# Two-layer RWKV, retention and spatial-gating mixer with feed-forward blocks

A Trainium2 kernel in Tile, and a series of changes to it. Each change is traced through the code, then its result is given.

Each of the `L` = 2 layers runs `mixer` (RWKV, retention and a spatial gating unit merged through tanh gates), then `wout`, then `ffn_up` and either `ffn_down` or, in the final layer, `last`, which uses weight sums prepared by `sums`. Operands are split into `hi` and `lo` F32R tiles, and `mm3` adds three TensorE products into a tile in PSUM. Weights arrive as units: `load` brings a raw tile in, mostly through the `wr` slots, on the sync queue, and `part` splits it on Scalar and Vector a few units ahead of use, following the recorded plan. SBUF tiles come from shared tags: "u" for general tiles, "r" for a second ring, "a" for the `NFP` = 39 slots of each layer's `ff` pool, and `wr`, `wh`, `wl` with three slots each. Semaphores follow from the tracked reads and writes, a tile gets its slot at its first write in the tag's code order, and chosen instructions are pinned to program order.

## The inputs

The reference program's inputs, by name, type and shape:

~~~text
x: float32 [1, 512, 1024]
norm1_g: float32 [2, 1024]
w_in: float32 [2, 1024, 7424]
rw_mu: float32 [2, 1792]
rw_w0: float32 [2, 512]
rw_w_up: float32 [2, 64, 512]
rw_a0: float32 [2, 512]
rw_a_up: float32 [2, 64, 512]
rw_g_up: float32 [2, 128, 512]
rw_k_k: float32 [2, 512]
rw_k_a: float32 [2, 512]
rw_r_k: float32 [2, 8, 64]
rw_lnx_g: float32 [2, 8, 64]
rw_lnx_b: float32 [2, 8, 64]
sg_ln_g: float32 [2, 512]
sg_ln_b: float32 [2, 512]
sg_w_s: float32 [2, 4, 128, 128]
sg_b: float32 [2, 4, 128]
w_branch: float32 [2, 3, 512, 1024]
w_out: float32 [2, 1024, 1024]
norm2_g: float32 [2, 1024]
ffn_w_up: float32 [2, 1024, 5632]
ffn_conv_w: float32 [2, 3, 5632]
ffn_conv_b: float32 [2, 5632]
ffn_w_down: float32 [2, 2816, 1024]
final_g: float32 [1024]
~~~

## The kernel

This version passes the check below. Parts that the changes do not touch are left out, as marked.

~~~python
import math
from contextlib import ExitStack, nullcontext, suppress
import numpy as np
import concourse.bass as bass
from concourse import mybir
F32 = mybir.dt.float32
F32R = mybir.dt.float32r
AF = mybir.ActivationFunctionType
ALU = mybir.AluOpType
AX = mybir.AxisListType
ADD, SUB, MUL, POW, MAX = ALU.add, ALU.subtract, ALU.mult, ALU.pow, ALU.max
L = 2
D = 1024
S = 512
NC = 4
NFF = 22
DFF = 2816
RWC, RETC, SGC = 1792, 1536, 1024
NU, NR, NFP = 31, 16, 39
FIRST = (12, 4, 0, 8)
FILL = (36, 2, 1)
KEPT = 6
SEQ = "0 H 0 S 0 U S U S 0 S 0 0 S 2 2 Y 0 0 2 1 2 1 2 1 2 1 2 1 2 1 1 1"
NRAW = 3
RING = 4096
AHEAD = {None: 2, "p": 4, "r": 3, "f": 3, "u": 5, "q": 4}
DEEP = 6
EXP_HALF = math.exp(-0.5)
PC = {}
# ... lines 30 to 34 left out
NPC = _o
CC = {}
# ... lines 37 to 40 left out
NCC = _o
class Emit:
    def __init__(self, ctx, tc, a, plan=None):
# ... lines 44 to 47 left out
        tp = lambda n, b, **k: ctx.enter_context(tc.tile_pool(name=n, bufs=b, **k))
# ... lines 49 to 57 left out
        self.cnt = 0
    def nm(self, s):
        self.cnt += 1
        return f"{s}_{self.cnt}"
    def u(self, shape=(128, 512), dt=F32, n="u"):
        return self.up.tile(list(shape), dt, name=self.nm(n), tag="u")
    def acc(self, shape=(128, 512)):
        return self.pa.tile(list(shape), F32, name=self.nm("acc"), tag="acc")
    def sm(self, shape=(128, 512)):
        return self.ps.tile(list(shape), F32, name=self.nm("sm"), tag="sm")
    def small(self, shape, n="s", bufs=None):
        kw = {} if bufs is None else {"bufs": bufs}
        return self.sp.tile(list(shape), F32, name=self.nm(n), tag=n, **kw)
    def rw(self, shape, n, bufs):
        return self.rwp.tile(list(shape), F32, name=self.nm(n), tag=n, bufs=bufs)
    def r(self, shape=(128, 512), dt=F32, n="r"):
        return self.rg.tile(list(shape), dt, name=self.nm(n), tag="r")
    def unit(self, name, l, i, c0, n=512):
        at = len(self.used)
        self.used.append((name, l, i, c0, n, self.pool))
        if self.plan is None:
            self.load(self.used[at])
            self.part(self.used[at])
            return self.parts.pop()
        assert self.plan[at] == self.used[at]
        done = 0
        while self.npart < len(self.plan):
            u = self.plan[self.npart]
            if u[5] == "p" and done > 1 and self.npart > at:
                break
            done += 1
            if self.npart > at and (self.npart - at > AHEAD[u[5]] or u[5] == "f" and self.fp is None):
                break
            while self.nraw < len(self.plan) and self.nraw < self.npart + (DEEP if self.plan[self.nraw][5] == "q" else NRAW):
                self.load(self.plan[self.nraw])
            self.part(u)
        return self.parts.pop(0)
    def kept(self, i):
        if self.keep:
            self.tc.keep_in_program_order(i)
    def load(self, u):
        name, l, i, c0, n, _ = u
        raw = self.u(n="wr") if u[5] == "q" and self.nraw % 2 else self.wp.tile([128, 512], F32, name=self.nm("wr"), tag="wr", bufs=NRAW)
        src = self.tsum[(l, *i)] if name == "tsum" else self.a[name][l, i]
        with self.tc.high_priority():
            self.kept(self.nc.sync.dma_start(raw[:, :n], src[:, c0:c0 + n]))
        self.raws.append(raw)
        self.nraw += 1
    def part(self, u):
        raw, n, pool = self.raws.pop(0), u[4], u[5]
        self.turn = (self.turn + 1) % 5 if pool in ("p", "q") else 4
        if pool is None or self.turn < 3:
            hi, lo = [self.wp.tile([128, 512], F32R, name=self.nm(t), tag=t, bufs=3) for t in ("wh", "wl")]
        else:
            hi, lo = [{"f": self.f, "r": self.r, "u": self.u, "p": self.u, "q": self.u}[pool](dt=F32R, n=t) for t in ("sh", "sl")]
        with self.tc.high_priority() if pool in (None, "p", "q") else nullcontext():
            self.kept(self.nc.scalar.copy(hi[:, :n], raw[:, :n]))
            self.kept(self.nc.vector.tensor_tensor(lo[:, :n], raw[:, :n], hi[:, :n], op=SUB))
        self.parts.append((hi, lo))
        self.npart += 1
    def split(self, src, al=None):
        al = al or self.u
        hi, lo = al(dt=F32R, n="hi"), al(dt=F32R, n="lo")
        self.nc.scalar.copy(hi, src)
        self.nc.vector.tensor_tensor(lo, src, hi, op=SUB)
        return hi, lo
    def mm3(self, ps, w, x, start, stop, **kw):
        (wh, wl), (xh, xl) = w, x
        def mm(*x, **y):
            i = self.nc.tensor.matmul(*x, **y, **kw)
            if self.pin:
                self.tc.keep_in_program_order(i)
        mm(ps, wh, xl, start=start, stop=False)
        mm(ps, wh, xh, start=False, stop=False)
        mm(ps, wl, xh, start=False, stop=stop)
    def matF(self, ps, w, xs):
        for _ in self.matFg(ps, w, xs):
            pass
    def matFg(self, ps, w, xs):
        K = len(xs)
        for k0 in range(0, K, 4):
            nk = min(4, K - k0)
            hi, lo = self.unit(*w[:3], w[3] + k0 * 128, nk * 128)
            for j in range(nk):
                k = k0 + j
                sl = slice(j * 128, j * 128 + 128)
                self.mm3(ps, (hi[:, sl], lo[:, sl]), xs[k], k == 0, k == K - 1)
            yield
    def colF(self, l, idx):
        ps = self.acc()
        self.matF(ps, ("wall", l, idx, 0), self.h)
        return ps
    def supK(self, l, idx):
        pss = [self.acc() for _ in range(NC)]
        for k in range(8):
            w = self.unit("wall", l, idx + k // 2, k % 2 * 512)
            xh, xl = self.h[k]
            for c in range(NC):
                cs = slice(c * 128, c * 128 + 128)
                self.mm3(pss[c], (xh[:, cs], xl[:, cs]), w, k == 0, k == 7)
            if k < 7:
                yield
        return pss
    def supT(self, l, idx):
        w = [self.unit("wall", l, idx + k // 2, k % 2 * 512) for k in range(8)]
        for c in range(NC):
            ps = self.acc()
            for k in range(8):
                (wh, wl), (xh, xl) = w[k], self.h[k]
                xh, xl = xh[:, c * 128:c * 128 + 128], xl[:, c * 128:c * 128 + 128]
                self.mm3(ps, (xh, xl), (wh, wl), k == 0, k == 7)
            yield c, ps
    def norm_z(self, st, xj, gname):
        g = self.p(gname, len(st["z"]))
        hi, lo = self.u(dt=F32R, n="hi"), self.u(dt=F32R, n="lo")
        self.kept(self.nc.scalar.activation(hi, xj, AF.Copy, scale=g))
        self.kept(self.nc.vector.scalar_tensor_tensor(lo, xj, g, hi, op0=MUL, op1=SUB))
        st["z"].append((hi, lo))
    def norm_sq(self, st, xj):
        sq = self.u(n="sq")
        self.kept(self.nc.scalar.activation(sq, xj, AF.Square))
        if st["acc"] is not None:
            self.kept(self.nc.vector.tensor_tensor(sq, st["acc"], sq, op=ADD))
        st["acc"] = sq
    def turned(self, o, T, t, q):
        self.nc.vector.transpose(T.rearrange("p (f j d) -> p j f d", j=4, d=32), t.rearrange("p (j f d) -> p j f d", j=4, d=32))
        d = self.trip(T, q)
        for f in range(4):
            q.dma_start(o[32 * f:32 * f + 32, :].rearrange("d (a x) -> d a x", a=4), d[:, f * 128:f * 128 + 128].rearrange("(a d) x -> d a x", d=32))
    def trip(self, t, q):
        d = self.dp.tile([128, 512], F32, name=self.nm("tr"))
        q.dma_start(d, t)
        return d
    def sums(self, l):
        P, V, po = self.nc.gpsimd, self.nc.vector, self.tc.keep_in_program_order
        for q in range(NFF // 2):
            b = [self.pp.tile([128, 512], F32, name=self.nm("pre"), tag="pre") for _ in range(4)]
            for i, t in enumerate(b):
                po(P.dma_start(t, self.a["wdt"][l - 1, 2 * q + i // 2][:, i % 2 * 512:i % 2 * 512 + 512]))
            yield
            for p, o, x, op in ((7, 3, 1, SUB), (5, 1, 0, SUB), (6, 0, 3, ADD), (4, 2, 0, SUB)):
                po(V.tensor_tensor(b[o], b[o], b[x], op=op))
                self.tsum[l, q, p] = self.dp.tile([128, 512], F32, name=self.nm("ts"))
                po(P.dma_start(self.tsum[l, q, p], b[o]))
                if p == 5:
                    yield
            yield
    def presum(self, l, ok=True):
        if ok and l == L - 1:
            next(self.sum, None)
    def norm_new(self):
        return {"z": [], "acc": None}
    def norm_stats(self, st):
        nc = self.nc
        pt = self.sm((128, 4))
        for c in range(NC):
            self.tc.keep_in_program_order(nc.tensor.matmul(pt[:, c:c + 1], st["acc"][:, c * 128:c * 128 + 128], self.c("ones")[:, 0:1], start=True, stop=True))
        ms = self.small((128, 4), "ms")
        nc.vector.tensor_scalar(ms, pt, 1.0 / D, 1e-6, op0=MUL, op1=ADD)
        self.rsT = self.small((128, 4), "rs")
        nc.gpsimd.tensor_tensor(self.rsT, ms, self.c("mhalf")[:, 0:4], op=POW)
    def norm_rows(self):
        pb = self.sm()
        for c in range(NC):
            self.tc.keep_in_program_order(self.nc.tensor.transpose(pb[:, c * 128:c * 128 + 128], self.rsT[:, c:c + 1].to_broadcast([128, 128]), self.c("ident")))
        self.rsF = self.small((128, 512), "rsF", bufs=1)
        self.nc.scalar.copy(self.rsF, pb)
    def norm_bcast(self, st, cols):
        nc, po = self.nc, self.tc.keep_in_program_order
# ... lines 227 to 231 left out
        nc.scalar.activation(rms, pb, AF.Sqrt, scale=1.0 / D, bias=self.c("eps"))
        self.rsF = self.small((128, 512), "rsF", bufs=1)
        for c in range(NC):
            cs = slice(c * 128, c * 128 + 128)
            nc.vector.reciprocal(self.rsF[:, cs], rms[:, cs])
        if cols:
            t = self.u((128, 4, 4, 32), n="rst")
# ... lines 239 to 242 left out
    def firstK(self, st):
        self.h, self.pin = st["z"], True
        pss = [self.acc() for _ in FIRST]
        for k in range(8):
# ... lines 247 to 250 left out
            hi, lo = self.unit("wk0", 0, k, 0)
            for i, ps in enumerate(pss):
                s = slice(i * 128, i * 128 + 128)
                self.mm3(ps, (hi[:, s], lo[:, s]), self.h[k], k == 0, k == 7)
        self.pin = False
        return pss
    def firstF(self, l, ids, st, at):
        self.h = st["z"]
        pss = [self.acc() for _ in ids]
        gs = [self.matFg(ps, ("wall", l, i, 0), self.h) for ps, i in zip(pss, ids)]
        self.pin = True
        for i, g in enumerate(gs + gs):
            if i == at:
                self.norm_bcast(st, l and ids[0] == 12)
            next(g)
        self.pin = False
        return pss
    def c(self, n):
        i = list(CC).index(n)
        end = list(CC.values())[i + 1] if i + 1 < len(CC) else NCC
        return self.con[:, CC[n]:end]
    def p(self, n, j):
        return self.pc[:, PC[n] + j:PC[n] + j + 1]
    def run(self):
        nc, tc, a, V = self.nc, self.tc, self.a, self.nc.vector
        self.con = self.cp.tile([128, NCC], F32, name="con")
        self.tsum = {}
        self.rst = self.cp.tile([128, 512], F32, name="rst")
        self.bonesR = self.cp.tile([128, 128], F32R, name="bonesR")
        self.ones = self.cp.tile([128, 128], F32R, name="ones")
        V.memset(self.rst, 1.0)
        wu = self.acc()
        for i in range(5):
            nc.tensor.matmul(wu[:, 0:256], self.rst[:, 0:128], self.rst[:, 256:512], start=True, stop=True)
        self.pc = self.sp.tile([128, 64], F32, name="g1", tag="g1", bufs=1)
# ... lines 286 to 288 left out
        with tc.high_priority():
            tc.keep_in_program_order(nc.scalar.dma_start(self.pc[:, 0:8], a["pcols"][0][:, PC["n1"]:PC["n1"] + 8]))
            for j in range(8):
                tc.keep_in_program_order((nc.scalar if j in (1, 3) else nc.sync).dma_start(xs[j], a["xT"][:, j, :]))
                if self.plan and j in (0, 1, 2):
                    self.load(self.plan[self.nraw])
        tc.keep_in_program_order(nc.scalar.copy(self.small((128, 1), "ms"), self.rst[:, 0:1]))
        tc.keep_in_program_order(nc.scalar.copy(self.ones, self.rst[:, 0:128]))
        for step in "z0 w z1 w z2 w z3 s0 s1 w z4 s2 z5 s3 w c z6 s4 w z7 s5 s6 s7 w w".split():
            if step == "w":
                if self.plan:
                    if self.nraw == self.npart:
                        self.load(self.plan[self.nraw])
                    self.part(self.plan[self.npart])
            elif step == "c":
                g1 = self.pc
                self.load_pc(0)
                tc.keep_in_program_order(nc.scalar.dma_start(self.con, a["con"]))
                self.pc, g1 = g1, self.pc
            elif step[0] == "z":
                self.norm_z(st, xs[int(step[1])], "n1")
            else:
                self.norm_sq(st, xs[int(step[1])])
        self.keep, self.pc = False, g1
        xd = [a["xT"][:, j, :] for j in range(8)]
        for l in range(L):
            mg = self.mixer(l, st)
            st = self.norm_new()
            x = self.wout(l, mg, xd, st)
            st["sq"] = self.split(st["acc"])
            act = self.ffn_up(l, st, x if l == L - 1 else None)
            if l == L - 1:
                self.last(act)
            else:
                st = self.norm_new()
                x, xd = self.ffn_down(l, act, x, st)
                st["sq"] = self.split(st["acc"])
            self.rp.__exit__(None, None, None)
            self.fp = None
    def load_pc(self, l):
        self.pc = self.sp.tile([128, NPC], F32, name=self.nm("pc"), tag="pc")
        self.tc.keep_in_program_order(self.nc.scalar.dma_start(self.pc, self.a["pcols"][l]))
    def mixer(self, l, nst):
        self.pool = None
        with self.tc.tile_pool(name=f"rw{l}", bufs=1) as rp:
            self.rwp = rp
            self.filler = self.fillers(l)
            st = self.rwkv(l, nst)
        for _ in self.filler:
            pass
        self.rp = self.tc.tile_pool(name=f"ff{l}", bufs=NFP)
        self.fp = self.rp.__enter__()
        self.gup, self.bs, self.ws = self.f(n="gup"), self.f((128, 4, 128), n="bs"), self.f((128, 4, 128), n="ws")
        with self.tc.high_priority():
            self.nc.sync.dma_start(self.gup, self.a["gup"][l])
        self.nc.sync.dma_start(self.bs.rearrange("p g i -> p (g i)"), self.a["sgb"][l:l + 1, :].to_broadcast([128, 512]))
        self.nc.sync.dma_start(self.ws, self.a["sgw"][l])
        self.pool = "f"
        sg, out = self.sgu_v(l), self.rwkv_out(l, *st)
        self.nc.vector.tensor_tensor(self.ws, self.ws, self.c("le").unsqueeze(1).to_broadcast([128, 4, 128]), op=MUL)
        self.qk = []
        for c in range(NC):
            self.qk.append(self.f(n="qkT"))
            self.turned(self.qk[c], self.f(n="qkt"), self.ro[c], self.nc.sync)
        self.wsp = self.split(self.ws.rearrange("p g i -> p (g i)"), self.f)
        for step in (sg, sg, out, sg, None, out, sg, out, out):
            next(step) if step else self.sgu_bias()
        yrw, ysg, mg, out, m2 = self.yrw, [], [], [], 0
        self.pool = "r"
        rest = self.sgu_u(l, range(2, 4))
        rows = iter([(None, 0, (0, 1)), (0, 1), (1, 2, (2,)), (2, 3, (3,)), (3, None)])
        for step in SEQ.split():
            if step == "S":
                ysg += self.ret_row(*next(rows))
            elif step == "H":
                self.ret_heads()
            elif step == "U":
                next(rest), next(rest)
            elif step == "Y":
                yret = self.ret_out()
            elif step == "0":
                mg.append(self.merge(l, 0, len(mg), yrw))
            elif step == "2":
                mg[m2] = self.merge(l, 2, m2, ysg, mg[m2])
                m2 += 1
            else:
                out.append(self.split(self.merge(l, 1, len(out), yret, mg[len(out)], self.nc.vector), self.f))
        return out
    def fillers(self, l):
        yield from self.gates(l)
        yield from self.ret_proj(l)
        self.ug = []
        yield from self.sgu_u(l, range(2))
    def gates(self, l):
        self.gd = {}
        for br in range(3):
            for m in range(8):
                pg = self.acc()
                g = self.matFg(pg, ("wall", l, 34 + br * 8 + m, 0), self.h)
                next(g)
                yield
                next(g)
                t = self.u(n="gth")
                self.nc.vector.tensor_tensor(t, pg, self.rsF, op=MUL)
                self.nc.scalar.activation(t, t, AF.Tanh, scale=0.5)
                d = self.dp.tile([128, 512], F32, name=self.nm("gd"))
                self.nc.scalar.dma_start(d, t)
                self.gd[br, m] = d
                yield
    def fill(self, n, pin=False):
        self.pin = pin
        for _ in range(n):
            next(self.filler, None)
        self.pin = False
    def f(self, shape=(128, 512), dt=F32, n="a"):
        return self.fp.tile(list(shape), dt, name=self.nm(n), tag="a")
    def rwkv(self, l, nst):
        nc, V, A, a = self.nc, self.nc.vector, self.nc.scalar, self.a
        T, P = nc.tensor, nc.gpsimd
        q8 = lambda t: t.rearrange("p (c t) -> p c t", t=64)
        pcol = lambda n, w: self.pc[:, PC[n]:PC[n] + w]
        omu = self.small((128, 14), "omu", bufs=1)
        po = self.tc.keep_in_program_order if l == 0 else lambda i: i
        po(V.tensor_scalar(omu, pcol("mu", 14), -1.0, 1.0, op0=MUL, op1=ADD))
# ... lines 413 to 419 left out
        po(V.tensor_scalar(nkk, pcol("kk", 4), -0.5, None, op0=MUL))
        n2, pr, sw = self.small((128, 4, 8), "n2"), self.small((128, 4, 16), "pr"), self.small((128, 4, 8), "sw")
        Ws = []
        for i in range(2):
# ... lines 424 to 431 left out
        def col(m):
            ps = ready.pop(m) if m in ready else self.colF(l, m)
            p = self.r(n="rwp")
            V.tensor_tensor(p, ps, self.rsF, op=MUL)
            t = self.r(n="rwc")
            A.activation(t, p, AF.Identity, scale=omu[:, m:m + 1])
            V.scalar_tensor_tensor(t[:, 1:], p[:, :511], self.p("mu", m), t[:, 1:], op0=MUL, op1=ADD)
            return t
# ... lines 440 to 453 left out
        GB = self.rwp.tile([128, 32, 128], F32, name=self.nm("GB"))
        F = self.rwp.tile([128, 4, 8], F32, name=self.nm("F"))
        xb, U, St = [self.rwp.tile([128, 4, 64], F32, name=self.nm(n)) for n in ("XB", "U", "S")]
# ... lines 457 to 459 left out
        def cols3(m):
            kc.append(col(4 + m))
            rc.append(col(m))
            Vf.append(col(8 + m))
# ... lines 464 to 517 left out
        def bonus(m):
            kp, r, v = kc[m], rc[m], Vf[m]
            V.scalar_tensor_tensor(kp, r, self.p("rk", m), kp, op0=MUL, op1=MUL)
            kh, kl = self.split(kp, self.r)
            pbn = self.sm()
            po(T.matmul(pbn, self.bonesR, kl, start=True, stop=False))
            po(T.matmul(pbn, self.bonesR, kh, start=False, stop=True))
            V.tensor_tensor(kp, v, pbn, op=MUL)
            bv.append(kp)
# ... lines 527 to 547 left out
        def turn(o, d, head):
            n = o.shape[1] // 2
            for h in range(2):
                for j in range(2):
                    r = 64 * head(h) + 32 * j
                    nc.sync.dma_start(o[r:r + 32, :].rearrange("d (e x) -> d e x", e=2), d[hv[h], j * n:j * n + n].rearrange("(e d) x -> d e x", d=32))
        def vturn(m):
            t, o = self.r(n="vT"), self.r(n="Vt")
            V.transpose(t.rearrange("p (j c d) -> p c j d", j=2, d=32), Vf[m].rearrange("p (c j d) -> p c j d", j=2, d=32))
            turn(o, self.trip(t, nc.sync), lambda h: 1 - h)
            Vf[m] = o
        def bturn(m, g):
            t, o = self.r(n="bkT"), self.r(n="bkS")
            V.transpose(t.rearrange("p (q c d) -> p c q d", c=4, d=32), BK[m][:, 4 * g:4 * g + 4].rearrange("p c a (e d) -> p c (a e) d", d=32))
            d = self.trip(t, nc.sync)
            for a in range(2):
                turn(o[:, 256 * a:256 * a + 256], d[:, 256 * a:256 * a + 256], lambda h: h ^ a)
            back.append((BK[m][:, 4 * g:4 * g + 4].rearrange("p c a (e d) -> p a c e d", d=32), o.rearrange("p (a e c d) -> p a c e d", a=2, e=2, d=32)))
# ... lines 566 to 577 left out
        def turns():
            for m in range(4):
                bturn(m, 0)
        self.solve(GB, n2, turns)
        yT, mh = [], [(m, h) for m in range(4) for h in range(2)]
        def mm(o, l, r, start=False):
            po(T.matmul(o, l, r, start=start, stop=True, skip_group_check=True))
# ... lines 585 to 588 left out
        Q = self.sm((128, 2, 4, 64))
        for m, h in mh:
            mm(Q[hv[h], 1, m, :], Y[m][hv[1 - h], 0, 0:64], vop(hv[1 - h], m, 0), m == 0)
        for c in range(8):
# ... lines 593 to 607 left out
            Q = self.sm((128, 2, 4, 64)) if c < 7 else None
# ... lines 609 to 671 left out
    def solve(self, G, n2, then):
        V, A, T = self.nc.vector, self.nc.scalar, self.nc.tensor
# ... lines 674 to 676 left out
        def diag(d):
            for i, R in enumerate(grp):
                g = G[R, :, 32 * (i % 2):32 * (i % 2) + 32]
                o, s = (d[R], g) if d is GD else (g, d[R])
                if i < 2:
                    A.copy(o, s)
                else:
                    self.nc.gpsimd.tensor_copy(o, s)
        GD = self.rw((128, 32, 32), "cs", 3)
# ... lines 686 to 688 left out
        NS = self.rw((128, 32, 32), "cs", 3)
        TS = self.rw((128, 32, 32), "cs", 3)
        TMP = self.rwp.tile([128, 288], F32, name=self.nm("TMP"))
# ... lines 692 to 704 left out
        TD = self.rw((128, 32, 32), "cs", 3)
        for e in (slice(0, 16), slice(16, 32)):
            V.transpose(TD[:, :, e].rearrange("p u s -> p s u"), TS[:, :, e].rearrange("p t s -> p s t"))
        TT = self.rw((128, 32, 32), "cs", 3)
# ... lines 709 to 771 left out
    def tabs(self, l, c):
        t = [self.u((128, 2, 256), n="tab") for _ in range(2)]
        for i in range(2):
            self.nc.gpsimd.dma_start(t[i], self.a["rot"][:, i, c:c + 2, :])
        return t
# ... lines 777 to 794 left out
    def ret_heads(self):
        A, V = self.nc.scalar, self.nc.vector
# ... lines 797 to 810 left out
    def ret_row(self, read, score, gates=()):
        nc, V, A, T, po = self.nc, self.nc.vector, self.nc.scalar, self.nc.tensor, self.tc.keep_in_program_order
        hv = [slice(0, 64), slice(64, 128)]
        out = [self.sgu_out(g) for g in gates]
        R, X, hd = self.R, [self.sm((128, 4, 128)) for _ in range(2)], [(j, h) for j in range(2) for h in range(2)]
        new = [True, True]
        def mm(h, i, lhsT, rhs, stop=True):
            po(T.matmul(X[h][:, i, :], lhsT, rhs, start=new[h], stop=stop, skip_group_check=True))
            new[h] = False
        if read is not None:
            v, g = self.vt[read], self.yg[read]
            for j, h in hd:
                i = 2 * j + h
                mm(h, j, self.sc[:, j, h, :], v[:, 128 * i:128 * i + 128], read == 0)
            for j, h in hd if read else ():
                mm(h, j, self.qF[read][hv[h], j, :], self.Rc[hv[h], j, :])
        if score is not None:
            for j, h in hd:
                mm(h, 2 + j, self.kF[score][hv[h], j, :], self.qF[score][hv[h], j, :])
        if read is not None:
            y = self.u((128, 2, 2, 128), n="ry")
            for h in range(2):
                A.copy(y[:, :, h, :], X[h][:, 0:2, :])
        if score is not None:
            sc = self.u((128, 2, 2, 128), n="sc")
            rm = self.c("rmask").rearrange("p (j h i) -> p j h i", h=2, i=128)
            for h in range(2):
                V.tensor_tensor(sc[:, :, h, :], X[h][:, 2:4, :], rm[:, :, h, :], op=MUL)
            self.sc, self.Rc = sc, R
            if score < NC - 1:
                kd, v = self.kd.pop(0), self.vt[score]
                pk = self.sm((128, 2, 128))
                for j, h in hd:
                    i = 2 * j + h
                    po(T.matmul(pk[hv[h], j, :], kd[:, i, :], v[:, 128 * i:128 * i + 128], start=j == 0, stop=True, skip_group_check=True))
# ... lines 846 to 851 left out
                self.R = Rn
        if read is not None:
            y = y.rearrange("p j h e -> p (j h) e")
            sq = self.u((128, 4, 128), n="rsq")
# ... lines 856 to 859 left out
            rr = self.small((128, 4), "rrr")
            nc.gpsimd.tensor_tensor(rr, ss, self.c("mhalf")[:, 0:4], op=POW)
            for i in range(4):
                o = g[:, 128 * i:128 * i + 128]
                V.scalar_tensor_tensor(o, y[:, i, :], rr[:, i:i + 1], o, op0=MUL, op1=MUL)
        return out
    def ret_out(self):
        out = []
        for h in range(4):
            pt = self.sm()
            for c in range(NC):
                self.tc.keep_in_program_order(self.nc.tensor.transpose(pt[:, c * 128:c * 128 + 128], self.yg[c][:, h * 128:h * 128 + 128], self.c("ident")))
            out.append(self.split(pt, self.f))
        return out
    def sgu_v(self, l):
        nc, V, A, a = self.nc, self.nc.vector, self.nc.scalar, self.a
        self.vg = []
        for c, ps in self.supT(l, 30):
            v = self.r(n="sgv")
            A.activation(v, ps, AF.Gelu, scale=self.rsT[:, c:c + 1])
            st = self.small((128, 6), "bst")
            V.bn_stats(st, v)
            mv = self.small((128, 2), "bmv")
            V.bn_aggr(mv, st)
            ve = self.small((128, 1), "bve")
            V.tensor_scalar(ve, mv[:, 1:2], 1e-6, None, op0=ADD)
            rs = self.small((128, 1), "brs")
            nc.gpsimd.tensor_tensor(rs, ve, self.c("mhalf")[:, 0:1], op=POW)
            V.tensor_scalar(v, v, mv[:, 0:1], rs[:, 0:1], op0=SUB, op1=MUL)
            self.vg.append(v)
            yield
    def sgu_u(self, l, gs):
        for g in gs:
            pu = self.acc()
            f = self.matFg(pu, ("wall", l, 26 + g, 0), self.h)
            next(f)
            yield
            next(f)
            ug = self.u(n="sgu")
            self.nc.vector.tensor_tensor(ug, pu, self.rsF, op=MUL)
            self.nc.scalar.activation(ug, ug, AF.Gelu)
            self.ug.append(ug)
            yield
    def sgu_bias(self):
        nc, V = self.nc, self.nc.vector
        bs = self.bs
        pb = self.sm((128, 4, 128))
        for i in (1, 0):
            nc.tensor.matmul(pb, self.ones, self.wsp[i], start=i == 1, stop=i == 0)
        for g in range(4):
            V.scalar_tensor_tensor(bs[:, g, :], pb[:, g, :], self.p("sb", g), bs[:, g, :], op0=MUL, op1=ADD)
    def sgu_out(self, g):
        V, T = self.nc.vector, self.nc.tensor
        pm = self.sm((128, 4, 128))
        for c in range(NC):
            self.tc.keep_in_program_order(T.matmul(pm[:, c, :], self.vg[c][:, g * 128:g * 128 + 128], self.ws[:, g, :], start=True, stop=True))
        t = self.u((128, 4, 128), n="sgm")
        V.scalar_tensor_tensor(t, pm, self.p("sg", g), self.bs[:, g, :].unsqueeze(1).to_broadcast([128, 4, 128]), op0=MUL, op1=ADD)
        t2 = t.rearrange("p c i -> p (c i)")
        V.tensor_tensor(t2, t2, self.ug[g], op=MUL)
        return self.split(t2, self.f)
    def merge(self, l, br, m, y, sum=None, add=None):
        nc = self.nc
        t = self.f(n="gth")
        nc.gpsimd.dma_start(t, self.gd[br, m])
        ps = self.acc()
        self.matF(ps, ("wall", l, 58 + br * 4 + m // 2, m % 2 * 512), y)
        nc.vector.scalar_tensor_tensor(t, t, 1.0, ps, op0=ADD, op1=MUL)
        if sum is None:
            return t
        (add or nc.gpsimd).tensor_tensor(sum, sum, t, op=ADD)
        return sum
    def wout(self, l, mg, xd, st):
        nc, V = self.nc, self.nc.vector
        out = []
        for m in range(8):
            xi = self.u(n="xi")
            nc.sync.dma_start(xi, xd[m])
            ps = self.acc()
            self.matF(ps, ("wall", l, 70 + m, 0), mg)
            V.scalar_tensor_tensor(xi, ps, 0.5, xi, op0=MUL, op1=ADD)
            out.append(xi)
            self.norm_z(st, xi, "n2")
            self.norm_sq(st, xi)
        return out
    def ffn_up(self, l, st, x):
        nc, V, A = self.nc, self.nc.vector, self.nc.scalar
        nt = [0]
        self.xt = []
        def at(**kw):
            nt[0] += 1
            return (self.f if nt[0] <= NFP else self.r)(dt=F32R, n="ah")
        act, pair = [], []
        first = self.firstF(l, (78, 79, 80), st, 3)
        self.sum = self.sums(l)
        self.presum(l)
        for i in range(NFF):
            if x and i % 2 == 1 and i < 17:
                o = self.r(n="xt")
                self.turned(o, self.r(n="xT"), x[i // 2], nc.gpsimd)
                self.xt.append(o.rearrange("p (a c d) -> p c a d", c=4, d=32))
            cs = []
            self.keep = l == L - 1 and i > 1
            for j in (i, NFF + i):
                ps = first.pop(0) if first else self.colF(l, 78 + 2 * i + (j >= NFF))
                if pair:
                    act.append(self.halves(*pair, i // 2 - 1, at))
                    pair = []
                u = self.u(n="fu")
                V.tensor_tensor(u, ps, self.rsF, op=MUL)
                t = self.u(n="cv")
                A.activation(t, u, AF.Identity, scale=self.p("cw2", j), bias=self.p("cb", j))
                V.scalar_tensor_tensor(t[:, 1:], u[:, :511], self.p("cw1", j), t[:, 1:], op0=MUL, op1=ADD)
                V.scalar_tensor_tensor(t[:, 2:], u[:, :510], self.p("cw0", j), t[:, 2:], op0=MUL, op1=ADD)
                cs.append(t)
                self.presum(l, i < NFF - 2 and (i % 2 or j > i))
            g, v = cs
            th = self.u(n="fth")
            A.activation(th, g, AF.Silu)
            V.scalar_tensor_tensor(th, th, 2.0, v, op0=MUL, op1=MUL)
            if l < L - 1:
                act.append(self.split(th, at))
            elif i % 2 == 0:
                even = th
            else:
                pair = [even, th]
        self.keep = False
        if pair:
            act.append(self.halves(*pair, NFF // 2 - 1, at))
        return act
    def halves(self, a, b, q, at):
        V, P, h = self.nc.vector, self.nc.gpsimd, [slice(0, 256), slice(256, 512)]
        s, d = [self.wp.tile([128, 512], F32, name=self.nm(t), tag=t, bufs=3) for t in ("wh", "wl")]
        ab = self.dp.tile([128, 512], F32, name=self.nm("ab"))
        if q % 2 == 0:
            self.s4 = self.dp.tile([128, 512], F32, name=self.nm("s4"))
        P.dma_start(ab[:, h[0]], a[:, h[0]])
        P.dma_start(ab[:, h[1]], b[:, h[0]])
        V.tensor_tensor(s[:, h[0]], a[:, h[1]], b[:, h[1]], op=ADD)
        V.tensor_tensor(s[:, h[1]], s[:, h[0]], a[:, h[0]], op=SUB)
        V.tensor_tensor(d[:, h[0]], b[:, h[0]], s[:, h[1]], op=SUB)
        P.dma_start(self.s4[:, h[q % 2]], d[:, h[0]])
        V.tensor_tensor(d[:, h[1]], a[:, h[0]], a[:, h[1]], op=SUB)
        t = hi, lo = at(), at()
        for o, x in ((h[0], d[:, h[1]]), (h[1], b[:, h[1]])):
            self.nc.scalar.copy(hi[:, o], x)
            V.tensor_tensor(lo[:, o], x, hi[:, o], op=SUB)
        return self.split(s, at), t, ab, self.s4
    def ffn_down(self, l, act, x, st):
        nc, V = self.nc, self.nc.vector
        self.load_pc(l + 1)
        xd = []
        for m in range(8):
            ps = self.acc()
            self.matF(ps, ("wdn", l, m, 0), act)
            V.scalar_tensor_tensor(x[m], ps, 0.5, x[m], op0=MUL, op1=ADD)
            self.norm_z(st, x[m], "n1")
            self.norm_sq(st, x[m])
            d = self.dp.tile([128, 512], F32, name=self.nm("xd"))
            nc.gpsimd.dma_start(d, x[m])
            xd.append(d)
        return x, xd
    def last(self, act):
        nc, V, A, P, po = self.nc, self.nc.vector, self.nc.scalar, self.nc.gpsimd, self.tc.keep_in_program_order
        Q, H = NFF // 2, [slice(0, 512), slice(512, 1024)]
        fg = [self.u(n="fg") for _ in range(2)]
        ss, bias = self.small((128, NC), "fss", 1), self.small((128, NC), "fbi", 1)
        self.pin = True
        def unit(p, q):
            if p > 3:
                return self.unit("tsum", L - 1, (q, p), 0)
            return self.unit("wdt", 0, 2 * q + (p > 1), 512 * (p == 3))
        def prod(ps, x, at, r, w, first, end, **kw):
            cs = slice(at + 128 * r, at + 128 * r + 128)
            self.mm3(ps, (x[0][:, cs], x[1][:, cs]), w, first, end, **kw)
        def fetch(src, n):
            o = self.u(n="sp")
            po(nc.sync.dma_start(o[:, :n], src[:, :n]))
            return o, n
        def both(o, n):
            hi, lo = self.f(dt=F32R, n="hi"), self.f(dt=F32R, n="lo")
            po(A.copy(hi[:, :n], o[:, :n]))
            po(V.tensor_tensor(lo[:, :n], o[:, :n], hi[:, :n], op=SUB))
            return hi, lo
        def side(i):
            if i % 4 == 1 and i // 4 < Q:
                raws.append(fetch(act[i // 4][2], 512))
            if i % 8 == 3 and i // 8 < 5:
                raws.append(fetch(act[i // 4 + 1][3], 512))
            if i == 42:
                raws.append(fetch(act[Q - 1][3], 256))
            if i >= 8 and i % 4 == 0:
                ab.append(both(*raws.pop(0)))
            if i >= 10 and i % 8 == 2 and len(s4) < 5:
                s4.append(both(*raws.pop(0)))
        def half(ps):
            t = self.u(n="e")
            po(A.activation(t, ps, AF.Copy, scale=0.5))
            return t
        def addx(ps, h, c):
            y = self.r(n="v")
            for j in range(4):
                v = lambda t: t[:, 128 * j:128 * j + 128].rearrange("p (a d) -> p a d", d=32)
                x = self.xt[4 * h + j][:, c]
                V.scalar_tensor_tensor(v(y), v(ps), 0.5, x, op0=MUL, op1=ADD)
            return y
        def plus(y, ps, z):
            return V.scalar_tensor_tensor(y, ps, 0.5, z, op0=MUL, op1=ADD)
        def square(y, s):
            return A.activation(self.u(n="sq")[:, 0:y.shape[1]], y, AF.Square, accum_out=s)
        def factor(s, b):
            rs = self.small((128, 1), "frs", 4)
            po(A.activation(rs, s, AF.Sqrt, scale=1.0 / D, bias=b))
            po(V.reciprocal(rs, rs))
            return rs
# ... lines 1075 to 1095 left out
        def go(p, q, r, w):
            x, at = {1: lambda: (ab[q], 0), 2: lambda: (ab[q], 256), 3: lambda: (s4[q // 2], q % 2 * 256)}[p]()
            prod(out[p][r], x, at, r, w, q == 0 and p > 1, q == Q - 1, skip_group_check=p == 1)
# ... lines 1099 to 1190 left out
_INV_FREQ = [float.fromhex(s) for s in (
# ... lines 1192 to 1224 left out
def _chunks(w):
    K, N = w.shape
    return w.reshape(K // 128, 128, N // 128, 128).transpose(2, 1, 0, 3).reshape(N // 128, 128, K)
def _tblock(w):
    return w.reshape(4, 2, 128, 512).transpose(0, 2, 1, 3).reshape(4, 128, 1024)
def _cols(v):
    return v.reshape(-1, 128).T
# ... lines 1232 to 1266 left out
def kernel(**inputs):
# ... lines 1268 to 1272 left out
    for last in (False, True):
        nc = _bacc.Bacc("TRN2", target_bir_lowering=False, num_devices=1, dynamic_dma_scratch_size=RING)
        args = {n: nc.dram_tensor(n, v.shape, F32, kind="ExternalInput").ap() for n, v in arrays.items()}
        args["out"] = nc.dram_tensor("out", (NC, 128, D), F32, kind="ExternalOutput").ap()
# ... lines 1277 to 1286 left out
~~~

## The check

Each version is built for the chip and then run in the instruction-level simulator with its race detector on. The run must end, and the outputs must be finite and agree with the reference within bounds. A version can fail by a data race (a PSUM bank conflict among them), a semaphore race, a deadlock, NaN or inf, wrong values, a read of memory that it has not written, or a refusal by the build. The simulator fills memory that was never written with NaN and refuses most reads of bytes that still belong to an earlier tile. Tile gives a tile its slot at its first write; tiles of one tag take their slots in the order in which the code first writes them, while other ready work may be reordered; a deadlock over slots is found when the kernel is built.

## Change 1, to the kernel above

~~~diff
--- before.py
+++ after.py
@@ -159,14 +159,19 @@
                 yield
         return pss
     def supT(self, l, idx):
-        w = [self.unit("wall", l, idx + k // 2, k % 2 * 512) for k in range(8)]
-        for c in range(NC):
-            ps = self.acc()
+        w = []
+        for cs in ((0, 1), (2, 3)):
+            pss = [self.acc() for _ in cs]
             for k in range(8):
-                (wh, wl), (xh, xl) = w[k], self.h[k]
-                xh, xl = xh[:, c * 128:c * 128 + 128], xl[:, c * 128:c * 128 + 128]
-                self.mm3(ps, (xh, xl), (wh, wl), k == 0, k == 7)
-            yield c, ps
+                if len(w) == k:
+                    w.append(self.unit("wall", l, idx + k // 2, k % 2 * 512))
+                xh, xl = self.h[k]
+                for ps, c in zip(pss, cs):
+                    self.mm3(ps, (xh[:, c * 128:c * 128 + 128], xl[:, c * 128:c * 128 + 128]), w[k], k == 0, k == 7)
+                if cs[0] and k in (2, 5):
+                    yield None, None
+            for c in cs:
+                yield c, pss[c % 2]
     def norm_z(self, st, xj, gname):
         g = self.p(gname, len(st["z"]))
         hi, lo = self.u(dt=F32R, n="hi"), self.u(dt=F32R, n="lo")
@@ -316,7 +321,7 @@
             st = self.norm_new()
             x = self.wout(l, mg, xd, st)
             st["sq"] = self.split(st["acc"])
-            act = self.ffn_up(l, st, x if l == L - 1 else None)
+            act = self.ffn_up(l, st, x)
             if l == L - 1:
                 self.last(act)
             else:
@@ -349,9 +354,9 @@
         self.qk = []
         for c in range(NC):
             self.qk.append(self.f(n="qkT"))
-            self.turned(self.qk[c], self.f(n="qkt"), self.ro[c], self.nc.sync)
+            self.turned(self.qk[c], self.f(n="qkt"), self.ro[c], self.nc.gpsimd)
         self.wsp = self.split(self.ws.rearrange("p g i -> p (g i)"), self.f)
-        for step in (sg, sg, out, sg, None, out, sg, out, out):
+        for step in (sg, sg, out, sg, out, sg, None, out, sg, out, sg):
             next(step) if step else self.sgu_bias()
         yrw, ysg, mg, out, m2 = self.yrw, [], [], [], 0
         self.pool = "r"
@@ -875,6 +880,9 @@
         nc, V, A, a = self.nc, self.nc.vector, self.nc.scalar, self.a
         self.vg = []
         for c, ps in self.supT(l, 30):
+            if ps is None:
+                yield
+                continue
             v = self.r(n="sgv")
             A.activation(v, ps, AF.Gelu, scale=self.rsT[:, c:c + 1])
             st = self.small((128, 6), "bst")
@@ -948,13 +956,15 @@
         self.xt = []
         def at(**kw):
             nt[0] += 1
-            return (self.f if nt[0] <= NFP else self.r)(dt=F32R, n="ah")
+            own = (self.u if 12 < nt[0] <= 28 else self.f) if l == L - 1 else self.f
+            return (own if nt[0] < 4 * (NFF // 2) else self.r)(dt=F32R, n="ah")
         act, pair = [], []
         first = self.firstF(l, (78, 79, 80), st, 3)
         self.sum = self.sums(l)
         self.presum(l)
+        zn = []
         for i in range(NFF):
-            if x and i % 2 == 1 and i < 17:
+            if l == L - 1 and i % 2 == 1 and i < 17:
                 o = self.r(n="xt")
                 self.turned(o, self.r(n="xT"), x[i // 2], nc.gpsimd)
                 self.xt.append(o.rearrange("p (a c d) -> p c a d", c=4, d=32))
@@ -965,8 +975,15 @@
                 if pair:
                     act.append(self.halves(*pair, i // 2 - 1, at))
                     pair = []
-                u = self.u(n="fu")
-                V.tensor_tensor(u, ps, self.rsF, op=MUL)
+                if l < L - 1 or 2 * i + (j > i) < 10:
+                    u = self.u(n="fu")
+                    V.tensor_tensor(u, ps, self.rsF, op=MUL)
+                    if l == L - 1 and not first:
+                        zn.append(self.renorm(x[len(zn)], len(zn)))
+                        if len(zn) == 8:
+                            self.h = zn
+                else:
+                    u = ps
                 t = self.u(n="cv")
                 A.activation(t, u, AF.Identity, scale=self.p("cw2", j), bias=self.p("cb", j))
                 V.scalar_tensor_tensor(t[:, 1:], u[:, :511], self.p("cw1", j), t[:, 1:], op0=MUL, op1=ADD)
@@ -987,6 +1004,10 @@
         if pair:
             act.append(self.halves(*pair, NFF // 2 - 1, at))
         return act
+    def renorm(self, x, k):
+        t = self.r(n="zt")
+        self.nc.vector.scalar_tensor_tensor(t, x, self.p("n2", k), self.rsF, op0=MUL, op1=MUL)
+        return self.split(t, self.f)
     def halves(self, a, b, q, at):
         V, P, h = self.nc.vector, self.nc.gpsimd, [slice(0, 256), slice(256, 512)]
         s, d = [self.wp.tile([128, 512], F32, name=self.nm(t), tag=t, bufs=3) for t in ("wh", "wl")]
~~~

The change splits `supT` into two-chunk passes, moves `turned` for `qk` to the gpsimd queue, feeds later last-layer columns from `renorm` tiles and raw PSUM, and re-routes `ah` tiles in `at`. Two things are to be checked: whether the `NFP` slots of tag "a" suffice for the `ah` and `zn` tiles live together in each layer, and whether `acc` slots free up while `supT` holds `pss` across yields.

In layer 0 `own` is `self.f`, and each of the `NFF` = 22 passes calls `self.split(th, at)`, so `nt[0]` runs to 44. The test `nt[0] < 4 * (NFF // 2)` sends calls 1 to 43 to tag "a", which has `NFP` = 39 slots; call 44 goes to `self.r`. `act` keeps all 44 tiles, and `ffn_down` reads each one for every `m` up to 7. Layer 0 makes no `zn` tiles.

The fortieth tile, the `lo` of `act[19]`, finds 39 slots held. Call 43 queues behind it, and call 44, the `lo` that reads call 43, cannot be written. `mixer` left `self.pool = "r"`, so `part` takes the later `sh` and `sl` from tag "r", behind call 44. The `wdn` weights for `m` = 7 never form, the three `wr` slots stay full, and no `act` tile is released. The circle is closed.

In the second pass of `supT`, `len(w)` is 8, so both `pss` tiles need only loaded weights and `self.h`; six `sg` steps match six yields. That place holds.

Verdict: it deadlocks.

Result: the version deadlocked.

~~~text
DeadlockException: Deadlock detected!
Tile ah_1526_7283 (needed by I-7285, InstTensorTensor from kernel.py::122) is waiting for a slot of tag 'a' of pool 'ff0' (bufs=39); all of that tag's slots are held by ah_1133_5552, ah_1134_5553, ah_1147_5608, ah_1148_5609, ah_1168_5701, ah_1169_5702, ah_1189_5794, ah_1190_5795, ah_1210_5887, ah_1211_5888, ah_1231_5980, ah_1232_5981, ah_1252_6073, ah_1253_6074, ah_1273_6166, ah_1274_6167, ah_1294_6259, ah_1295_6260, ah_1315_6352, ah_1316_6353, ah_1336_6445, ah_1337_6446, ah_1357_6538, ah_1358_6539, ah_1378_6631, ah_1379_6632, ah_1399_6724, ah_1400_6725, ah_1420_6817, ah_1421_6818, ah_1441_691 [cut]
Tile wr_1574_7493 (needed by I-7494, InstDMACopy from kernel.py::103) is waiting for a slot of tag 'wr' of pool 'wp' (bufs=3); all of that tag's slots are held by wr_1558_7423, wr_1561_7441, wr_1571_7475.
[cut]
~~~

## Change 2, to the kernel above

~~~diff
--- before.py
+++ after.py
@@ -159,14 +159,19 @@
                 yield
         return pss
     def supT(self, l, idx):
-        w = [self.unit("wall", l, idx + k // 2, k % 2 * 512) for k in range(8)]
-        for c in range(NC):
-            ps = self.acc()
+        w = []
+        for cs in ((0, 1), (2, 3)):
+            pss = [self.acc() for _ in cs]
             for k in range(8):
-                (wh, wl), (xh, xl) = w[k], self.h[k]
-                xh, xl = xh[:, c * 128:c * 128 + 128], xl[:, c * 128:c * 128 + 128]
-                self.mm3(ps, (xh, xl), (wh, wl), k == 0, k == 7)
-            yield c, ps
+                if len(w) == k:
+                    w.append(self.unit("wall", l, idx + k // 2, k % 2 * 512))
+                xh, xl = self.h[k]
+                for ps, c in zip(pss, cs):
+                    self.mm3(ps, (xh[:, c * 128:c * 128 + 128], xl[:, c * 128:c * 128 + 128]), w[k], k == 0, k == 7)
+                if cs[0] and k in (2, 5):
+                    yield None, None
+            for c in cs:
+                yield c, pss[c % 2]
     def norm_z(self, st, xj, gname):
         g = self.p(gname, len(st["z"]))
         hi, lo = self.u(dt=F32R, n="hi"), self.u(dt=F32R, n="lo")
@@ -316,7 +321,7 @@
             st = self.norm_new()
             x = self.wout(l, mg, xd, st)
             st["sq"] = self.split(st["acc"])
-            act = self.ffn_up(l, st, x if l == L - 1 else None)
+            act = self.ffn_up(l, st, x)
             if l == L - 1:
                 self.last(act)
             else:
@@ -349,9 +354,9 @@
         self.qk = []
         for c in range(NC):
             self.qk.append(self.f(n="qkT"))
-            self.turned(self.qk[c], self.f(n="qkt"), self.ro[c], self.nc.sync)
+            self.turned(self.qk[c], self.f(n="qkt"), self.ro[c], self.nc.gpsimd)
         self.wsp = self.split(self.ws.rearrange("p g i -> p (g i)"), self.f)
-        for step in (sg, sg, out, sg, None, out, sg, out, out):
+        for step in (sg, sg, out, sg, out, sg, None, out, sg, out, sg):
             next(step) if step else self.sgu_bias()
         yrw, ysg, mg, out, m2 = self.yrw, [], [], [], 0
         self.pool = "r"
@@ -875,6 +880,9 @@
         nc, V, A, a = self.nc, self.nc.vector, self.nc.scalar, self.a
         self.vg = []
         for c, ps in self.supT(l, 30):
+            if ps is None:
+                yield
+                continue
             v = self.r(n="sgv")
             A.activation(v, ps, AF.Gelu, scale=self.rsT[:, c:c + 1])
             st = self.small((128, 6), "bst")
@@ -953,8 +961,9 @@
         first = self.firstF(l, (78, 79, 80), st, 3)
         self.sum = self.sums(l)
         self.presum(l)
+        zn = []
         for i in range(NFF):
-            if x and i % 2 == 1 and i < 17:
+            if l == L - 1 and i % 2 == 1 and i < 17:
                 o = self.r(n="xt")
                 self.turned(o, self.r(n="xT"), x[i // 2], nc.gpsimd)
                 self.xt.append(o.rearrange("p (a c d) -> p c a d", c=4, d=32))
@@ -965,14 +974,21 @@
                 if pair:
                     act.append(self.halves(*pair, i // 2 - 1, at))
                     pair = []
-                u = self.u(n="fu")
-                V.tensor_tensor(u, ps, self.rsF, op=MUL)
+                if l < L - 1 or 2 * i + (j > i) < 10:
+                    u = self.u(n="fu")
+                    V.tensor_tensor(u, ps, self.rsF, op=MUL)
+                    if l == L - 1 and not first:
+                        zn.append(self.renorm(x[len(zn)], len(zn)))
+                        if len(zn) == 8:
+                            self.h = zn
+                else:
+                    u = ps
                 t = self.u(n="cv")
                 A.activation(t, u, AF.Identity, scale=self.p("cw2", j), bias=self.p("cb", j))
                 V.scalar_tensor_tensor(t[:, 1:], u[:, :511], self.p("cw1", j), t[:, 1:], op0=MUL, op1=ADD)
                 V.scalar_tensor_tensor(t[:, 2:], u[:, :510], self.p("cw0", j), t[:, 2:], op0=MUL, op1=ADD)
                 cs.append(t)
-                self.presum(l, i < NFF - 2 and (i % 2 or j > i))
+                self.presum(l, 5 <= i < NFF - 2)
             g, v = cs
             th = self.u(n="fth")
             A.activation(th, g, AF.Silu)
@@ -987,9 +1003,13 @@
         if pair:
             act.append(self.halves(*pair, NFF // 2 - 1, at))
         return act
+    def renorm(self, x, k):
+        t = self.r(n="zt")
+        self.nc.vector.scalar_tensor_tensor(t, x, self.p("n2", k), self.rsF, op0=MUL, op1=MUL)
+        return self.split(t, self.f)
     def halves(self, a, b, q, at):
         V, P, h = self.nc.vector, self.nc.gpsimd, [slice(0, 256), slice(256, 512)]
-        s, d = [self.wp.tile([128, 512], F32, name=self.nm(t), tag=t, bufs=3) for t in ("wh", "wl")]
+        s, d = [self.r(n=t) for t in ("hs", "hd")]
         ab = self.dp.tile([128, 512], F32, name=self.nm("ab"))
         if q % 2 == 0:
             self.s4 = self.dp.tile([128, 512], F32, name=self.nm("s4"))
~~~

The change splits `supT` into two-chunk passes, adds `renorm` to last-layer `ffn_up`, starts most `presum` steps later, and gives `halves` its `s` and `d` from tag "r". Two things are to be checked: whether every `tsum` entry is written before `last` loads it, and whether the `ah` and `zn` tiles in tag "a" get slots without waiting on columns that themselves wait on `halves`.

`sums` yields three times for each of 11 groups. `ffn_up` steps it once before the loop, and `5 <= i < NFF - 2` adds 15 passes of two columns, 30 steps; the replaced condition also gave 30. After 31 steps ten groups are written and the eleventh's rows are requested, so `last` takes over at an unchanged point.

In tag "a" `renorm` holds 16 tiles until column 43, the last `colF`, and `at` sends calls 1 to 39 there, kept in `act` for `last`. Since 39 − 16 = 23, call 24, the `lo` of `self.split(s, at)` for `q` = 5, gets no slot.

Its `s` stays in tag "r". Calls 25 to 39 queue behind it, so each later `halves` leaves both `hs` and `hd` there beside the `xt` tiles, and the columns' `sh` and `sl` need that tag. Write order binds as well: call 40, at `i` = 20, is an "r" tile that reads call 39, and the weights coded after it wait. Column 43 never runs, `zn` keeps its slots, and call 24 waits on columns that wait on `halves`.

Verdict: it deadlocks.

Result: the version deadlocked.

~~~text
DeadlockException: Deadlock detected!
Tile ah_3163_15013 (needed by I-15015, InstTensorTensor from kernel.py::122) is waiting for a slot of tag 'a' of pool 'ff1' (bufs=39); all of that tag's slots are held by ah_2878_13869, ah_2879_13870, ah_2880_13875, ah_2881_13876, ah_2938_14100, ah_2939_14101, ah_2940_14106, ah_2941_14107, ah_2995_14328, ah_2996_14329, ah_2997_14334, ah_2998_14335, ah_3051_14555, ah_3052_14556, ah_3053_14561, ah_3054_14562, ah_3106_14781, ah_3107_14782, ah_3108_14787, ah_3109_14788, ah_3160_15006, ah_3161_15007, ah_3162_15012, hi_2851_13761, hi_2863_13810, hi_2884_13883, hi_2896_13932, hi_2912_13993, hi_2924_1 [cut]
[cut]
~~~

## Change 3, to the kernel above

This one passes the check and is taken as given; a later change starts from it.

~~~diff
--- before.py
+++ after.py
@@ -159,14 +159,19 @@
                 yield
         return pss
     def supT(self, l, idx):
-        w = [self.unit("wall", l, idx + k // 2, k % 2 * 512) for k in range(8)]
-        for c in range(NC):
-            ps = self.acc()
+        w = []
+        for cs in ((0, 1), (2, 3)):
+            pss = [self.acc() for _ in cs]
             for k in range(8):
-                (wh, wl), (xh, xl) = w[k], self.h[k]
-                xh, xl = xh[:, c * 128:c * 128 + 128], xl[:, c * 128:c * 128 + 128]
-                self.mm3(ps, (xh, xl), (wh, wl), k == 0, k == 7)
-            yield c, ps
+                if len(w) == k:
+                    w.append(self.unit("wall", l, idx + k // 2, k % 2 * 512))
+                xh, xl = self.h[k]
+                for ps, c in zip(pss, cs):
+                    self.mm3(ps, (xh[:, c * 128:c * 128 + 128], xl[:, c * 128:c * 128 + 128]), w[k], k == 0, k == 7)
+                if cs[0] and k in (2, 5):
+                    yield None, None
+            for c in cs:
+                yield c, pss[c % 2]
     def norm_z(self, st, xj, gname):
         g = self.p(gname, len(st["z"]))
         hi, lo = self.u(dt=F32R, n="hi"), self.u(dt=F32R, n="lo")
@@ -316,7 +321,7 @@
             st = self.norm_new()
             x = self.wout(l, mg, xd, st)
             st["sq"] = self.split(st["acc"])
-            act = self.ffn_up(l, st, x if l == L - 1 else None)
+            act = self.ffn_up(l, st, x)
             if l == L - 1:
                 self.last(act)
             else:
@@ -349,9 +354,9 @@
         self.qk = []
         for c in range(NC):
             self.qk.append(self.f(n="qkT"))
-            self.turned(self.qk[c], self.f(n="qkt"), self.ro[c], self.nc.sync)
+            self.turned(self.qk[c], self.f(n="qkt"), self.ro[c], self.nc.gpsimd)
         self.wsp = self.split(self.ws.rearrange("p g i -> p (g i)"), self.f)
-        for step in (sg, sg, out, sg, None, out, sg, out, out):
+        for step in (sg, sg, out, sg, out, sg, None, out, sg, out, sg):
             next(step) if step else self.sgu_bias()
         yrw, ysg, mg, out, m2 = self.yrw, [], [], [], 0
         self.pool = "r"
@@ -875,6 +880,9 @@
         nc, V, A, a = self.nc, self.nc.vector, self.nc.scalar, self.a
         self.vg = []
         for c, ps in self.supT(l, 30):
+            if ps is None:
+                yield
+                continue
             v = self.r(n="sgv")
             A.activation(v, ps, AF.Gelu, scale=self.rsT[:, c:c + 1])
             st = self.small((128, 6), "bst")
@@ -948,13 +956,15 @@
         self.xt = []
         def at(**kw):
             nt[0] += 1
-            return (self.f if nt[0] <= NFP else self.r)(dt=F32R, n="ah")
+            own = (self.u if 8 < nt[0] <= 24 else self.f) if l == L - 1 else self.f
+            return (own if nt[0] <= NFP else self.r)(dt=F32R, n="ah")
         act, pair = [], []
         first = self.firstF(l, (78, 79, 80), st, 3)
         self.sum = self.sums(l)
         self.presum(l)
+        zn = []
         for i in range(NFF):
-            if x and i % 2 == 1 and i < 17:
+            if l == L - 1 and i % 2 == 1 and i < 17:
                 o = self.r(n="xt")
                 self.turned(o, self.r(n="xT"), x[i // 2], nc.gpsimd)
                 self.xt.append(o.rearrange("p (a c d) -> p c a d", c=4, d=32))
@@ -965,14 +975,21 @@
                 if pair:
                     act.append(self.halves(*pair, i // 2 - 1, at))
                     pair = []
-                u = self.u(n="fu")
-                V.tensor_tensor(u, ps, self.rsF, op=MUL)
+                if l < L - 1 or 2 * i + (j > i) < 10:
+                    u = self.u(n="fu")
+                    V.tensor_tensor(u, ps, self.rsF, op=MUL)
+                    if l == L - 1 and not first:
+                        zn.append(self.renorm(x[len(zn)], len(zn)))
+                        if len(zn) == 8:
+                            self.h = zn
+                else:
+                    u = ps
                 t = self.u(n="cv")
                 A.activation(t, u, AF.Identity, scale=self.p("cw2", j), bias=self.p("cb", j))
                 V.scalar_tensor_tensor(t[:, 1:], u[:, :511], self.p("cw1", j), t[:, 1:], op0=MUL, op1=ADD)
                 V.scalar_tensor_tensor(t[:, 2:], u[:, :510], self.p("cw0", j), t[:, 2:], op0=MUL, op1=ADD)
                 cs.append(t)
-                self.presum(l, i < NFF - 2 and (i % 2 or j > i))
+                self.presum(l, 5 <= i < NFF - 2)
             g, v = cs
             th = self.u(n="fth")
             A.activation(th, g, AF.Silu)
@@ -987,9 +1004,13 @@
         if pair:
             act.append(self.halves(*pair, NFF // 2 - 1, at))
         return act
+    def renorm(self, x, k):
+        t = self.r(n="zt")
+        self.nc.vector.scalar_tensor_tensor(t, x, self.p("n2", k), self.rsF, op0=MUL, op1=MUL)
+        return self.split(t, self.f)
     def halves(self, a, b, q, at):
         V, P, h = self.nc.vector, self.nc.gpsimd, [slice(0, 256), slice(256, 512)]
-        s, d = [self.wp.tile([128, 512], F32, name=self.nm(t), tag=t, bufs=3) for t in ("wh", "wl")]
+        s, d = [self.r(n=t) for t in ("hs", "hd")]
         ab = self.dp.tile([128, 512], F32, name=self.nm("ab"))
         if q % 2 == 0:
             self.s4 = self.dp.tile([128, 512], F32, name=self.nm("s4"))
~~~

## Change 4, on top of change 3

~~~diff
--- before.py
+++ after.py
@@ -989,7 +989,7 @@
                 V.scalar_tensor_tensor(t[:, 1:], u[:, :511], self.p("cw1", j), t[:, 1:], op0=MUL, op1=ADD)
                 V.scalar_tensor_tensor(t[:, 2:], u[:, :510], self.p("cw0", j), t[:, 2:], op0=MUL, op1=ADD)
                 cs.append(t)
-                self.presum(l, 5 <= i < NFF - 2)
+                self.presum(l, i < NFF - 2 and (i % 2 or j > i))
             g, v = cs
             th = self.u(n="fth")
             A.activation(th, g, AF.Silu)
@@ -1010,7 +1010,7 @@
         return self.split(t, self.f)
     def halves(self, a, b, q, at):
         V, P, h = self.nc.vector, self.nc.gpsimd, [slice(0, 256), slice(256, 512)]
-        s, d = [self.r(n=t) for t in ("hs", "hd")]
+        s, d = [self.wp.tile([128, 512], F32, name=self.nm(t), tag=t, bufs=3) for t in ("wh", "wl")]
         ab = self.dp.tile([128, 512], F32, name=self.nm("ab"))
         if q % 2 == 0:
             self.s4 = self.dp.tile([128, 512], F32, name=self.nm("s4"))
~~~

The change restores the earlier `presum` condition in `ffn_up` and returns `s` and `d` in `halves` to the `wh` and `wl` tags of `wp`. Two things are to be checked: whether the three slots of `wh` and `wl` turn over between `part` and `halves` with `self.keep` set, and whether the `sums` steps, pinned on Vector and gpsimd, never wait on work placed behind them.

`mixer` leaves `self.pool = "r"`, so `part` writes the columns' weights to `sh` and `sl` in tag "r", and `halves` takes one `wh` and one `wl` per call. `s` is freed by `self.split(s, at)` and `d` by the copies into `t` and the `s4` store, so turnover rests on `ah` slots. Of 44 calls, 9 to 24 use tag "u", 40 to 44 use "r", which no longer carries `hs` and `hd`, and 8 + 15 = 23 use "a"; with 16 `zn` tiles that is 39 = `NFP`. The sixteen "u" tiles start at `i` = 6, after column 9 has read the sixteen `st["z"]` tiles for the last time. Each `s` and `d` is released, and three slots suffice, as they do in the kernel above, whose `halves` draws on the same tags.

The restored condition gives 10 odd passes of two steps and 10 even passes of one: 30, as many as `5 <= i < NFF - 2`, and never later at any `i`. A step's loads fill `pre` tiles freed by earlier stores, its Vector operations read tiles loaded earlier, and its stores read those results. None touches `ah` or `acc`. All that a pinned step waits for is coded ahead of it.

Verdict: it passes the check.

Result: the version passed the check.

## Change 5, on top of change 4

~~~diff
--- before.py
+++ after.py
@@ -1005,7 +1005,7 @@
             act.append(self.halves(*pair, NFF // 2 - 1, at))
         return act
     def renorm(self, x, k):
-        t = self.r(n="zt")
+        t = self.u(n="zn")
         self.nc.vector.scalar_tensor_tensor(t, x, self.p("n2", k), self.rsF, op0=MUL, op1=MUL)
         return self.split(t, self.f)
     def halves(self, a, b, q, at):
~~~

The change allocates the temporary `t` in `renorm` from tag "u" rather than tag "r". Two things are to be checked: whether tag "u" has a slot for each such `t` while `x`, the `st["z"]` pairs, `fu` and `cv` are live, and whether each `t` can be released through `split` into `self.f` before the next "u" tiles in write order are needed.

In layer 0, `self.split(st["acc"])` after `wout` has 27 "u" tiles alive at once: eight `xi`, sixteen of `st["z"]`, the `sq` accumulator, its `hi` and its `lo`. The columns and `ffn_down` still need the first 24, so the tag has at least 27 slots. `renorm` runs at columns 2 to 9, counting `2 * i + (j > i)`, when `rsF` is complete and its inputs are free. Column 2 needs 16 `st["z"]`, 8 `x`, the even `fth`, `fu` and `t`: 27. Column 3 has lost `x[0]`, already turned and renormed, and gained a `cv`: 16 + 7 + 1 + 1 + 1 + 1 = 27. Columns 4 to 9 need at most 26, since `halves` frees each pair and `x[1]` goes at `i` = 3. Each `t` has a slot.

`t` is read only by `self.split(t, self.f)`. By column 9 tag "a" holds 16 `zn` tiles and the 8 `ah` tiles of `q` = 0 and 1, 24 of 39, so that split waits for nothing coded later. `t` is gone before the same column's `cv`, which in column 3 takes the count back to 27.

Verdict: it passes the check.

Result: the version passed the check.

## Change 6, to the kernel above

~~~diff
--- before.py
+++ after.py
@@ -316,7 +316,7 @@
             st = self.norm_new()
             x = self.wout(l, mg, xd, st)
             st["sq"] = self.split(st["acc"])
-            act = self.ffn_up(l, st, x if l == L - 1 else None)
+            act = self.ffn_up(l, st, x)
             if l == L - 1:
                 self.last(act)
             else:
~~~

The change passes `x` to `ffn_up` in every layer, so the `turned` calls that fill `self.xt` also run in the first layer. Two things are to be checked: whether the added `xT` and `xt` tiles share tag "r" with the `ah` tiles that `ffn_down` holds without a stall, and whether `turned` finishes reading each `x[m]` before `ffn_down` overwrites it.

In layer 0 the branch now runs at the eight odd `i` from 1 to 15, with one `xT` and one `xt` in tag "r" each time. `xT` is read only by `self.trip`. `xt` is written by four DMAs and read by nobody in this layer: `addx` sits in `last`, called when `l == L - 1`, and the next `ffn_up` starts with `self.xt = []`. Both tiles are released by DMAs that need only `x[i // 2]`, complete since `wout`. The `ah` tiles in "r" are calls 40 to 44, and call 40 falls at `i` = 19, after the eighth turn. Layer 0 thus carries five long-lived tiles there, where layer 1 carries five plus eight `xt`. There is no stall.

In `turned` only `nc.vector.transpose` reads `x[m]`; the DMAs read `T` and its DRAM copy. `ffn_down` overwrites `x[m]` with a Vector instruction coded later, so the tracked write-after-read edge places it behind the transpose. Its `ps` also sums `act[21]`, split at `i` = 21, while the last transpose is coded at `i` = 15 and needs nothing from `ffn_down`. The residual is read intact.

Verdict: it passes the check.

Result: the version passed the check.
